# A change to a kernel

A Trainium2 kernel in Tile for eight cores. Each change is traced through the code before it is run; then its result is given, and at the end why.

## The inputs

From the reference program:

~~~python
D_MODEL = 1024
BATCH = 1
SEQ = 256
DEPTH = 1
BLOCK = 128
A_GROUPS = 4
A_GROUP_DIM = 128
A_WIDTH = A_GROUPS * A_GROUP_DIM
B_HEADS = 4
B_QK_DIM = 64
B_V_DIM = 2 * B_QK_DIM
B_QK_WIDTH = B_HEADS * 2 * B_QK_DIM
B_WIDTH = B_HEADS * B_V_DIM
C_HEADS = 8
C_HEAD_DIM = 64
C_WIDTH = C_HEADS * C_HEAD_DIM
N_BRANCHES = 3
GATE_WIDTH = N_BRANCHES * D_MODEL
IN_SPLITS = (A_WIDTH, A_WIDTH, B_QK_WIDTH, B_QK_WIDTH, B_WIDTH, C_WIDTH, C_WIDTH, C_WIDTH, GATE_WIDTH)
IN_WIDTH = 2 * A_WIDTH + 2 * B_QK_WIDTH + B_WIDTH + 3 * C_WIDTH + GATE_WIDTH
N_EXPERTS = 16
N_GROUPS = 4
EXPERTS_PER_GROUP = N_EXPERTS // N_GROUPS
TOP_K = 2
D_FF_EXPERT = 512
EPS = 1e-6
kernel_name = "hybrid_gated_gmlp_diffattn_stickbreak_groupmoe"
_drawn_inputs = setup_float32
def setup_float32(seed: int = 0) -> dict:
    key = jax.random.key(0)
    ks = jax.random.split(key, 20)
    f32 = jnp.float32
    resid = (2 * DEPTH) ** -0.5
    nrm = lambda k, shape, s: jax.random.normal(k, shape, dtype=f32) * s
    return {
        "x": nrm(ks[0], (BATCH, SEQ, D_MODEL), 1.0),
        "norm_mix_gain": 1.0 + nrm(ks[1], (DEPTH, D_MODEL), 0.02),
        "w_in": nrm(ks[2], (DEPTH, D_MODEL, IN_WIDTH), D_MODEL ** -0.5),
        "gmlp_w_s": nrm(ks[3], (DEPTH, A_GROUPS, BLOCK, BLOCK), BLOCK ** -0.5),
        "gmlp_b_s": 1.0 + nrm(ks[4], (DEPTH, A_GROUPS, BLOCK), 0.02),
        "gmlp_v_gain": 1.0 + nrm(ks[5], (DEPTH, A_WIDTH), 0.02),
        "diff_lambda": nrm(ks[6], (DEPTH, 4, B_QK_DIM), 0.1),
        "diff_subln_gain": 1.0 + nrm(ks[7], (DEPTH, B_V_DIM), 0.02),
        "w_up_a": nrm(ks[8], (DEPTH, A_WIDTH, D_MODEL), A_WIDTH ** -0.5),
        "w_up_b": nrm(ks[9], (DEPTH, B_WIDTH, D_MODEL), B_WIDTH ** -0.5),
        "w_up_c": nrm(ks[10], (DEPTH, C_WIDTH, D_MODEL), C_WIDTH ** -0.5),
        "w_out": nrm(ks[11], (DEPTH, D_MODEL, D_MODEL), D_MODEL ** -0.5 * resid),
        "norm_ffn_gain": 1.0 + nrm(ks[12], (DEPTH, D_MODEL), 0.02),
        "router_w": nrm(ks[13], (D_MODEL, N_EXPERTS), D_MODEL ** -0.5),
        "router_bias": nrm(ks[14], (N_EXPERTS,), 0.01),
        "moe_w1": nrm(ks[15], (DEPTH, N_EXPERTS, D_MODEL, D_FF_EXPERT), D_MODEL ** -0.5),
        "moe_w3": nrm(ks[16], (DEPTH, N_EXPERTS, D_MODEL, D_FF_EXPERT), D_MODEL ** -0.5),
        "moe_w2": nrm(ks[17], (DEPTH, N_EXPERTS, D_FF_EXPERT, D_MODEL), D_FF_EXPERT ** -0.5 * resid),
        "final_gain": 1.0 + nrm(ks[18], (D_MODEL,), 0.02),
    }
def setup_float32(seed=0):
    import zlib
    import numpy as np
    out = dict(_drawn_inputs(seed))
    spreads = {}
    factors = {'norm_mix_gain': 2.781,
     'gmlp_b_s': 19.294,
     'gmlp_v_gain': 27.903,
     'final_gain': 24.51,
     'diff_lambda': 5.671,
     'diff_subln_gain': 64.0,
     'norm_ffn_gain': 8.0,
     'router_bias': 4.012}
    for name, (base, spread) in spreads.items():
        noise = np.random.default_rng([zlib.crc32(name.encode()), seed]).standard_normal(out[name].shape)
        drawn = base * np.exp(spread * noise) if base else spread * noise
        out[name] = __import__('jax').numpy.asarray(drawn.astype(out[name].dtype))
    for name, factor in factors.items():
        out[name] = (out[name] * factor).astype(out[name].dtype)
    return out
def setup_inputs():
    return {k: jnp.asarray(v).astype(jnp.bfloat16) for k, v in setup_float32(0).items()}
~~~

## The kernel

This version passes the check below.

~~~python
import math
import ml_dtypes
import numpy as np
import concourse.bass as bass
from concourse import mybir
BF = mybir.dt.bfloat16
F32 = mybir.dt.float32
I32 = mybir.dt.int32
AF = mybir.ActivationFunctionType
OP = mybir.AluOpType
AX = mybir.AxisListType
GRP = [list(range(8))]
ALL = ("core_a", "core_b", "hbm")
PAIR = ("core_a", "core_b")
NEG = -1.0e30
EPS = 1e-6
LAMBDA_INIT = 0.2
DEPTH = 3
WARM0 = 8
NG = (7, 3, 3)
def input_shard_spec():
    return {
        "gmlp_w_s": (None, PAIR, None, None),
        "gmlp_b_s": (None, PAIR, None),
        "gmlp_v_gain": (None, ALL),
        "w_up_a": (None, None, ALL),
        "w_up_b": (None, None, ALL),
        "w_up_c": (None, None, ALL),
        "w_out": (None, None, ALL),
        "router_w": (ALL, None),
        "moe_w1": (None, PAIR, None, "hbm"),
        "moe_w3": (None, PAIR, None, "hbm"),
        "moe_w2": (None, PAIR, "hbm", None),
    }
def _tables():
    bf = ml_dtypes.bfloat16
    i = np.arange(128)
    lt = (i[:, None] < i[None, :]).astype(np.float32)
    sel = np.zeros((128, 64), np.float32)
    for j in range(2):
        sel[i, 32 * j + 16 * j + i % 16] = 1.0
    shared_bf = np.concatenate(
        [
            np.eye(128),
            lt,
            np.ones((128, 128)),
            np.where(lt > 0, 0.0, NEG),
            (i[:, None] <= i[None, :]).astype(np.float32),
            sel,
            -1000.0 * np.eye(128),
        ],
        axis=1,
    ).astype(bf)
    neg4 = np.where(np.arange(4)[None, :] < np.arange(4)[:, None], -1e-20, 0.0).reshape(1, 16)
    shared_f = np.concatenate(
        [
            np.eye(128),
            -(i[:, None] >= i[None, :]).astype(np.float32),
            -np.ones((128, 128)),
            np.broadcast_to(i[None, :] - 1000.0, (128, 128)),
            np.broadcast_to(neg4, (128, 16)),
            (i[:, None] % 32 == i[None, :] % 32).astype(np.float32),
        ],
        axis=1,
    ).astype(np.float32)
    bias = np.zeros((8, 128, 256), np.float32)
    own = np.zeros((8, 128, 64), np.float32)
    thr = np.zeros((8, 128, 4), np.float32)
    for c in range(8):
        slope = 2.0 ** (-2.0 * (c // 2 + 1))
        q = (c % 2) * 128 + i[:, None]
        k = np.arange(256)[None, :]
        bias[c] = np.where(k <= q, -slope * (q - k), NEG)
        t = np.arange(32)
        own[c, 32 * (c % 4) + t, 32 * (c // 4) + t] = 1.0
        thr[c, :, : c // 2] = -1e-20
    mine = np.concatenate([bias, own, thr], axis=2).astype(bf)
    return shared_bf, shared_f, mine.reshape(8 * 128, -1)
def kernel(tc, ins, outs):
    nc = tc.nc
    out = outs[0]
    V, S, G, T = nc.vector, nc.scalar, nc.gpsimd, nc.tensor
    tb_bf, tb_f, tb_mine = _tables()
    d_bf = nc.inline_tensor(tb_bf, name="tbl_bf")
    d_f = nc.inline_tensor(tb_f, name="tbl_f")
    d_mine = nc.inline_tensor(tb_mine, name="tbl_mine")
    NM = tb_mine.shape[1]
    pid = nc.sync.partition_id()
    pidv = nc.vector.partition_id()
    grp_v = pidv // 2
    half_v = pidv % 2
    half_t = nc.tensor.partition_id() % 2
    grp_g = nc.gpsimd.partition_id() // 2
    from contextlib import ExitStack
    with ExitStack() as es:
        es.enter_context(tc.manual_schedule())
        sb = es.enter_context(tc.sbuf_pool(name="sb", bufs=1))
        psb = es.enter_context(tc.psum_pool(name="psb", bufs=8))
        def bank(shape, name, dt=F32):
            return psb.tile(shape, dt, name=name, tag="bank")
        def st(shape, name, dt=F32, tag=None):
            if tag is None:
                return sb.tile(shape, dt, name=name)
            return sb.tile(shape, dt, name=name, tag=tag)
        wz = st([128, 512], "wz", BF)
        V.memset(wz[:], 0.0)
        x_sb = st([128, 2, 1024], "x_sb", BF)
        xin = ins["x"][0].rearrange("(j p) d -> p j d", p=128)
        idt = st([128, 128], "idt", BF)
        idb = idt[:]
        prm1 = st([8, 128], "prm1", BF)
        rg = st([1, 4], "rg", BF)
        nc.sync.dma_start(idb, d_bf[:, 0:128])
        nc.scalar.dma_start(prm1[:], ins["norm_mix_gain"][0].rearrange("(k p) -> k p", p=128))
        nc.sync.dma_start(x_sb[:, 0, :], xin[:, 0, :])
        nc.scalar.dma_start(x_sb[:, 1, :], xin[:, 1, :])
        w_in = ins["w_in"][0].rearrange("(k p) n -> p k n", p=128)
        def load_in(dst, off):
            n = dst.shape[-1]
            nc.sync.dma_start(dst, w_in[:, :, bass.ds(off, n)])
        w_bq = st([128, 8, 128], "w_bq", BF)
        w_bk = st([128, 8, 128], "w_bk", BF)
        w_cqk = st([128, 8, 128], "w_cqk", BF)
        w_v = st([128, 8, 320], "w_v", BF)
        w_g = [st([128, 8, 128], f"w_g{b}", BF) for b in range(3)]
        hd = pid // 2
        load_in(w_bk[:], 1536 + hd * 128)
        load_in(w_bq[:], 1024 + hd * 128)
        load_in(w_v[:, :, 64:192], 2048 + hd * 128)
        load_in(w_v[:, :, 0:64], 512 + pid * 64)
        load_in(w_v[:, :, 192:256], 3584 + pid * 64)
        load_in(w_v[:, :, 256:320], pid * 64)
        mine = st([128, NM], "mine", BF)
        nc.sync.dma_start(mine[:], d_mine[bass.ds(pid * 128, 128), :])
        load_in(w_cqk[:, :, 0:64], 2560 + pid * 64)
        load_in(w_cqk[:, :, 64:128], 3072 + pid * 64)
        ssva = st([128, 8, 2], "ssva")
        cm0 = tc.collective(replica_groups=GRP, shared_outs=[ssva[:]], sems=1)
        c0c = cm0.__enter__()
        cbf = st([128, 832], "cbf", BF)
        nc.gpsimd.dma_start(cbf[:, 128:832], d_bf[:, 128:832])
        ltb, oneb, maskc, leb = (cbf[:, k * 128 : (k + 1) * 128] for k in range(1, 5))
        selb = [cbf[:, 640:672], cbf[:, 672:704]]
        nidb = cbf[:, 704:832]
        prm = st([32, 128], "prm", BF)
        V.memset(prm[:], 0.0)
        ws_sb = st([128, 128], "ws_sb", BF)
        nc.gpsimd.dma_start(ws_sb[:], ins["gmlp_w_s"][0, 0])
        nc.gpsimd.dma_start(prm[8:16, :], ins["norm_ffn_gain"][0].rearrange("(k p) -> k p", p=128))
        nc.gpsimd.dma_start(prm[16:17, :], ins["diff_subln_gain"][:, :])
        nc.gpsimd.dma_start(prm[19:20, :], ins["gmlp_b_s"][0])
        vg = st([128, 64], "vg", BF)
        nc.gpsimd.dma_start(vg[:], ins["gmlp_v_gain"][:, :].broadcast_to([128, 64]))
        lam_sb = st([128, 256], "lam_sb", BF)
        nc.gpsimd.dma_start(lam_sb[:], ins["diff_lambda"][:, :, :].rearrange("a b c -> a (b c)").broadcast_to([128, 256]))
        nc.sync.dma_start(prm[17:18, :], ins["norm_ffn_gain"][:, bass.ds(pid * 128, 128)])
        for b in range(3):
            load_in(w_g[b][:], 4096 + b * 1024 + pid * 128)
        chain = []
        depth = [DEPTH]
        SYNC = mybir.DependencyInfo(mybir.DependencyClass.Sync, mybir.DependencyReason.DATA)
        def bg(dst, src, after=None):
            d = nc.sync.dma_start(dst, src)
            if after is not None:
                tc.add_manual_dep(d.ins, after.ins.name, SYNC, reason="leave the queues to the exchange")
            if len(chain) >= depth[0]:
                tc.add_manual_dep(d.ins, chain[-depth[0]].ins.name, SYNC, reason="few weight loads in flight")
            chain.append(d)
        x_own = st([128, 2, 128], "x_own", BF)
        nc.sync.dma_start(x_own[:], xin[:, :, bass.ds(pid * 128, 128)])
        rw = st([128, 16], "rw", BF)
        nc.sync.dma_start(rw[:], ins["router_w"][:, :])
        cf = st([128, 272], "cf", F32)
        nc.sync.dma_start(cf[:], d_f[:, 384:656])
        iota = cf[:, 0:128]
        neg4 = cf[:, 128:144]
        blk = cf[:, 144:272]
        rb = st([128, 16], "rb", BF)
        nc.sync.dma_start(rb[:], ins["router_bias"][:].unsqueeze(0).broadcast_to([128, 16]))
        w_ac = st([128, 8, 128], "w_ac", BF)
        bg(w_ac[0:64], ins["w_up_a"][0].rearrange("(r p) n -> p r n", p=64))
        bg(w_ac[64:128], ins["w_up_c"][0].rearrange("(r p) n -> p r n", p=64))
        w_ub = st([128, 4, 128], "w_ub", BF)
        bg(w_ub[:], ins["w_up_b"][0].rearrange("(h p) n -> p h n", p=128))
        w_o = st([128, 8, 128], "w_o", BF)
        bg(w_o[:], ins["w_out"][0].rearrange("(r p) n -> p r n", p=128))
        w13 = st([128, 4, 8, 512], "w13", BF)
        w2 = st([128, 4, 2, 1024], "w2", BF)
        fg = st([128, 256], "fg", BF)
        moe = []
        for e in range(4):
            for kh in range(2):
                kr = slice(kh * 4, kh * 4 + 4)
                moe.append((w13[:, e, kr, 0:256], ins["moe_w1"][0, e].rearrange("(k p) f -> p k f", p=128)[:, kr]))
                moe.append((w13[:, e, kr, 256:512], ins["moe_w3"][0, e].rearrange("(k p) f -> p k f", p=128)[:, kr]))
        for e in range(4):
            for f in range(2):
                moe.append((w2[:, e, f], ins["moe_w2"][0, e, f * 128 : (f + 1) * 128, :]))
        for c in range(4):
            moe.append((fg[32 * c : 32 * c + 32, :], ins["final_gain"][256 * c : 256 * c + 256].unsqueeze(0).broadcast_to([32, 256])))
        moe_it = iter(moe)
        def load_moe(n, after=None):
            for _ in range(n):
                p = next(moe_it, None)
                if p is not None:
                    bg(p[0], p[1], after)
                    after = None
        load_moe(NG[0])
        epsc = st([128, 1], "epsc")
        V.memset(epsc[:], EPS)
        onef = st([128, 128], "onef")
        V.memset(onef[:], 1.0)
        nones = st([128, 128], "nones")
        V.memset(nones[:], -1.0)
        nhalf = st([128, 2], "nhalf")
        G.memset(nhalf[:], -0.5)
        idf_t = st([128, 128], "idf")
        idf = idf_t[:]
        def rsqrt(dst, src_ms, n):
            G.tensor_tensor(dst, src_ms, nhalf[:, 0:n], op=OP.pow)
        def keep_warm(n, cols=512, after=None):
            if n:
                wp = bank([128, 512], "wp")
                for i in range(n):
                    m = T.matmul(wp[:, 0:cols], wz[:, 0:128], wz[:, 0:cols], start=True, stop=True)
                    if i == 0 and after is not None:
                        tc.add_manual_dep(m.ins, after.ins.name, mybir.DependencyInfo(mybir.DependencyClass.Sync, mybir.DependencyReason.DATA), reason="keep the array's clock up")
        keep_warm(WARM0)
        wr = bank([128, 128], "wr")
        T.matmul(wr[:], wz[:, 0:128], wz[:, bass.ds(half_t * 128, 128)], start=True, stop=True)
        pp1 = bank([128, 8], "pp1", BF)
        T.transpose(pp1[:], prm1[:], idb[0:8, 0:8])
        gmix_t = st([128, 8], "gmix")
        V.tensor_copy(gmix_t[:], pp1[:])
        gmix = gmix_t[:]
        V.tensor_copy(idf, idb)
        ssx = st([128, 2], "ssx")
        junk = st([128, 1024], "junk", BF)
        junkx = st([128, 1024], "junkx", BF)
        warm = st([128, 1], "warm")
        S.activation(warm[:], epsc[:], AF.Exp)
        S.activation(junk[:], x_sb[:, 0, :], AF.Square, accum_out=ssx[:, 0:1])
        V.scalar_tensor_tensor(junkx[:], x_sb[:, 1, :], 1.0, x_sb[:, 1, :], OP.mult, OP.mult, accum_out=ssx[:, 1:2])
        xh = st([128, 8, 256], "xh", BF)
        xl = st([128, 8, 256], "xl", BF)
        xps = [bank([128, 2, 256], f"xp{q}", BF) for q in range(4)]
        for j in range(2):
            for k in range(8):
                T.transpose(xps[k // 2][:, k % 2, j * 128 : (j + 1) * 128], x_sb[:, j, k * 128 : (k + 1) * 128], idb)
        p_bk = bank([128, 256], "p_bk")
        p_bq = bank([128, 128], "p_bq")
        korder = (0, 2, 1, 3, 4, 6, 5, 7)
        def bq_mm(n):
            k = korder[n]
            for h, xx in enumerate((xh, xl)):
                T.matmul(p_bq[:], w_bq[:, k], xx[:, k, bass.ds(half_t * 128, 128)], start=(h == 0 and n == 0), stop=(h == 1 and n == 7))
        for n, k in enumerate(korder):
            S.activation(xh[:, k], xps[k // 2][:, k % 2], AF.Copy, scale=gmix[:, k : k + 1])
            V.scalar_tensor_tensor(xl[:, k], xps[k // 2][:, k % 2], gmix[:, k : k + 1], xh[:, k], OP.mult, OP.subtract)
            for h, xx in enumerate((xh, xl)):
                T.matmul(p_bk[:], w_bk[:, k], xx[:, k], start=(h == 0 and n == 0), stop=(h == 1 and n == 7))
            if n >= 4:
                bq_mm(n - 4)
        for n in range(4, 8):
            bq_mm(n)
        msx = st([128, 2], "msx")
        G.tensor_scalar(msx[:], ssx[:], 1.0 / 1024, EPS, OP.mult, OP.add)
        rsx = st([128, 2], "rsx")
        rsqrt(rsx[:], msx[:], 2)
        regw = st([1, 2], "regw", BF)
        V.tensor_copy(regw[:, 0:1], wz[0:1, bass.ds(grp_v, 1)])
        dgx = st([128, 2, 128], "dgx")
        for j in range(2):
            G.tensor_scalar(dgx[:, j], idf, rsx[:, j : j + 1], None, OP.mult)
        def proj_T(ps, w, ks=range(8)):
            for k in ks:
                for h, xx in enumerate((xh, xl)):
                    T.matmul(ps, w[:, k], xx[:, k], start=(h == 0 and k == 0), stop=(h == 1 and k == 7))
        rbp = bank([128, 256], "rbp")
        T.matmul(rbp[:], onef[:], dgx[:].rearrange("p j t -> p (j t)"), start=True, stop=True)
        rB = st([128, 256], "rB")
        S.copy(rB[:], rbp[:])
        rq = st([128, 128], "rq")
        V.tensor_scalar(rq[:], rB[:, bass.ds(half_v * 128, 128)], 0.125, None, OP.mult)
        bk = st([128, 256], "bk")
        bq = st([128, 128], "bq")
        V.tensor_tensor(bq[:], p_bq[:], rq[:], op=OP.mult)
        V.tensor_tensor(bk[:], p_bk[:], rB[:], op=OP.mult)
        rB8 = st([64, 256], "rB8")
        G.tensor_scalar(rB8[:], rB[0:64], 0.125, None, OP.mult)
        ntri = st([128, 128], "ntri")
        G.tensor_scalar(ntri[:], ltb, -1.0, None, OP.add)
        G.tensor_copy(regw[:, 1:2], wz[0:1, bass.ds(grp_g, 1)])
        HG = st([128, 4, 2, 128], "HG", BF)
        G.memset(HG[:], 0.0)
        y1 = [st([128, 2, 256], f"y1{c}", BF) for c in range(4)]
        for c in range(4):
            G.memset(y1[c][:], 0.0)
        p_v = [bank([128, 320], f"p_v{j}") for j in range(2)]
        def v_mm(j):
            for k in range(8):
                for h, xx in enumerate((xh, xl)):
                    T.matmul(p_v[j][:], xx[:, k, j * 128 : (j + 1) * 128], w_v[:, k], start=(h == 0 and k == 0), stop=(h == 1 and k == 7))
        va = st([128, 2, 64], "va")
        ug = st([128, 2, 64], "ug")
        vb = st([128, 2, 128], "vb")
        vc = st([128, 2, 64], "vc")
        ssv = st([128, 2], "ssv")
        junk2 = st([128, 64], "junk2")
        v_mm(0)
        sbp = [bank([128, 256], "sbp0"), bank([128, 256], "sbp1")]
        for m in range(2):
            T.matmul(sbp[m][:], bq[64 * m : 64 * m + 64, :], bk[64 * m : 64 * m + 64, :], start=True, stop=False)
        for m in range(2):
            T.matmul(sbp[m][:], idb, mine[:, 0:256], start=False, stop=True)
        wsp = bank([128, 128], "wsp", BF)
        T.transpose(wsp[:], ws_sb[:], idb)
        pp = bank([128, 32], "pp", BF)
        T.transpose(pp[:], prm[:], idb[0:32, 0:32])
        lss = st([128, 2], "lss")
        for m in range(2):
            V.scalar_tensor_tensor(junk2[:], lam_sb[:, m * 128 : m * 128 + 64], 1.0, lam_sb[:, m * 128 + 64 : m * 128 + 128], OP.mult, OP.mult, accum_out=lss[:, m : m + 1])
        V.tensor_scalar(vb[:, 0], p_v[0][:, 64:192], rsx[:, 0:1], None, OP.mult)
        S.activation(vc[:, 0], p_v[0][:, 192:256], AF.Copy, scale=rsx[:, 0:1])
        lex = st([128, 2], "lex")
        S.activation(lex[:], lss[:], AF.Exp)
        nmx = st([128, 2], "nmx")
        ssm = st([128, 2], "ssm")
        eb = [st([128, 256], f"eb{m}") for m in range(2)]
        for m in range(2):
            V.reduce_max(nmx[:, m : m + 1], sbp[m][:], axis=AX.X, negate=True)
            S.activation(eb[m][:], sbp[m][:], AF.Exp, bias=nmx[:, m : m + 1], accum_out=ssm[:, m : m + 1])
        v_mm(1)
        S.activation(warm[:], epsc[:], AF.Gelu_apprx_tanh)
        nlam = st([128, 1], "nlam")
        V.scalar_tensor_tensor(nlam[:], lex[:, 1:2], -LAMBDA_INIT, lex[:, 0:1], OP.add, OP.subtract)
        rsm = st([128, 2], "rsm")
        V.reciprocal(rsm[:], ssm[:])
        c1 = st([128, 1], "c1")
        V.tensor_tensor(c1[:], rsm[:, 1:2], nlam[:], op=OP.mult)
        e1s = st([128, 256], "e1s")
        V.tensor_scalar(e1s[:], eb[1][:], c1[:, 0:1], None, OP.mult)
        ab = st([128, 256], "ab")
        V.scalar_tensor_tensor(ab[:], eb[0][:], rsm[:, 0:1], e1s[:], OP.mult, OP.add)
        p_c = bank([128, 256], "p_c")
        proj_T(p_c[:], w_cqk, range(0, 4))
        abp = bank([128, 2, 128], "abp")
        for kt in range(2):
            T.transpose(abp[:, kt], ab[:, kt * 128 : (kt + 1) * 128], idf)
        proj_T(p_c[:], w_cqk, range(4, 8))
        wsT = st([128, 128], "wsT", BF)
        V.tensor_tensor(wsT[:], wsp[:], leb, op=OP.mult)
        pt = st([128, 32], "pt")
        V.tensor_copy(pt[:], pp[:])
        gffn = st([128, 8], "gffn")
        V.tensor_scalar(gffn[:], pt[:, 8:16], 32.0, None, OP.mult)
        gsub = st([128, 1], "gsub")
        V.tensor_scalar(gsub[:], pt[:, 16:17], 1.0 - LAMBDA_INIT, None, OP.mult)
        for j in range(2):
            S.activation(va[:, j], p_v[j][:, 0:64], AF.Gelu_apprx_tanh, scale=rsx[:, j : j + 1])
        for j in range(2):
            V.scalar_tensor_tensor(junk2[:], va[:, j], 1.0, va[:, j], OP.mult, OP.mult, accum_out=ssv[:, j : j + 1])
        inc0 = c0c.remote_dma_broadcast_einops(ssva[:], ssv[:], remote_sem=c0c.sems[0], repeat="R p f -> S p R f")
        c0c.wait_inc(c0c.sems[0], inc0, acquire=[ssva[:]])
        cm0.__exit__(None, None, None)
        V.tensor_scalar(vb[:, 1], p_v[1][:, 64:192], rsx[:, 1:2], None, OP.mult)
        for j in range(2):
            S.activation(ug[:, j], p_v[j][:, 256:320], AF.Gelu_apprx_tanh, scale=rsx[:, j : j + 1])
        S.activation(vc[:, 1], p_v[1][:, 192:256], AF.Copy, scale=rsx[:, 1:2])
        abT = st([128, 2, 128], "abT")
        V.tensor_copy(abT[:], abp[:])
        S.activation(warm[:], epsc[:], AF.Softplus)
        yA = st([128, 8, 2, 256], "yAC", BF)
        yB = st([128, 8, 2, 128], "yB", BF)
        msv = st([128, 2], "msv")
        V.reduce_sum(msv[:], ssva[:].rearrange("p r j -> p j r"), axis=AX.X)
        msv2 = st([128, 2], "msv2")
        G.tensor_scalar(msv2[:], msv[:], 1.0 / 512, EPS, OP.mult, OP.add)
        rsv = st([128, 2], "rsv")
        rsqrt(rsv[:], msv2[:], 2)
        cm1 = tc.collective(replica_groups=GRP, shared_outs=[yA[0:64], yA[64:128], yB[:]], sems=3)
        c1c = cm1.__enter__()
        sA, sB, sC = c1c.sems
        op_ = bank([128, 128], "op_")
        for kt in range(2):
            T.matmul(op_[:], abT[:, kt], vb[:, kt], start=kt == 0, stop=kt == 1)
        ob = st([128, 128], "ob")
        S.copy(ob[:], op_[:])
        cq = st([64, 256], "cq")
        ck = st([64, 256], "ck")
        V.tensor_tensor(cq[:], p_c[0:64], rB8[:], op=OP.mult)
        V.tensor_tensor(ck[:], p_c[64:128], rB[64:128], op=OP.mult)
        osq = st([128, 128], "osq")
        sso = st([128, 1], "sso")
        V.scalar_tensor_tensor(osq[:], ob[:], 1.0, ob[:], OP.mult, OP.mult, accum_out=sso[:])
        mso = st([128, 1], "mso")
        G.tensor_scalar(mso[:], sso[:], 1.0 / 128, EPS, OP.mult, OP.add)
        rso = st([128, 1], "rso")
        rsqrt(rso[:], mso[:], 1)
        dgo = st([128, 128], "dgo")
        G.tensor_scalar(dgo[:], idf, rso[:, 0:1], None, OP.mult)
        tg = st([128, 3, 256], "tg")
        gf = st([128, 3, 256], "gf")
        p_g = []
        def gate_mm(b, ks=range(8)):
            if len(p_g) <= b:
                p_g.append(bank([128, 256], f"p_g{b}"))
            proj_T(p_g[b][:], w_g[b], ks)
        def gate_ev(b):
            V.tensor_tensor(gf[:, b], p_g[b][:], rB[:], op=OP.mult)
        gate_mm(0, range(0, 2))
        zc = bank([128, 384], "zc")
        MK = dict(stop=True, skip_group_check=True)
        T.matmul(zc[:, 0:256], ck[:, 0:128], cq[:, 0:256], start=True, **MK)
        T.matmul(zc[:, 0:128], idb, maskc, start=False, **MK)
        T.matmul(zc[:, 256:384], ck[:, 128:256], cq[:, 128:256], start=False, **MK)
        T.matmul(zc[:, 256:384], idb, maskc, start=False, **MK)
        sp = st([128, 384], "sp")
        S.activation(sp[:], zc[:], AF.Softplus)
        S.activation(warm[:], epsc[:], AF.Exp)
        vhi = st([128, 2, 64], "vhi", BF)
        vlo = st([128, 2, 64], "vlo", BF)
        for j in range(2):
            V.tensor_scalar(vhi[:, j], va[:, j], rsv[:, j : j + 1], None, OP.mult)
            V.scalar_tensor_tensor(vlo[:, j], va[:, j], rsv[:, j : j + 1], vhi[:, j], OP.mult, OP.subtract)
        gate_mm(0, range(2, 4))
        mxp = bank([128, 2, 64], "mxp")
        for j in range(2):
            T.matmul(mxp[:, j], wsT[:], vhi[:, j], start=True, stop=False)
            T.matmul(mxp[:, j], wsT[:], vlo[:, j], start=False, stop=True)
        mx = st([128, 2, 64], "mx")
        V.tensor_tensor(mx[:], mxp[:], vg[:].unsqueeze(1).broadcast_to([128, 2, 64]), op=OP.mult)
        ya = st([128, 2, 64], "ya")
        V.scalar_tensor_tensor(ya[:], mx[:], pt[:, 19:20], ug[:], OP.add, OP.mult)
        T.matmul(zc[:, 0:256], ntri[:], sp[:, 0:256], start=False, **MK)
        T.matmul(zc[:, 128:256], nones[:], sp[:, 256:384], start=False, **MK)
        T.matmul(zc[:, 256:384], ntri[:], sp[:, 256:384], start=False, **MK)
        ac = st([128, 384], "ac")
        S.activation(ac[:], zc[:], AF.Exp)
        yap = bank([64, 256], "yap")
        for j in range(2):
            T.transpose(yap[:, j * 128 : (j + 1) * 128], ya[:, j], idf)
        ybp = bank([128, 128], "ybp")
        T.matmul(ybp[:], ob[:], dgo[:], start=True, stop=True)
        tA = st([128, 2, 256], "tAC", BF)
        tB = st([128, 2, 128], "tB", BF)
        S.copy(tA[0:64, 0], yap[:])
        V.tensor_tensor(tA[0:64, 1], yap[:], tA[0:64, 0], op=OP.subtract)
        incA = c1c.remote_dma_broadcast_einops(yA[0:64], tA[0:64], remote_sem=sA, repeat="R p h f -> S p R h f")
        S.activation(tB[:, 0], ybp[:], AF.Copy, scale=gsub[:, 0:1])
        V.scalar_tensor_tensor(tB[:, 1], ybp[:], gsub[:, 0:1], tB[:, 0], OP.mult, OP.subtract)
        incB = c1c.remote_dma_broadcast_einops(yB[:], tB[:], remote_sem=sB, repeat="R p h f -> S p R h f")
        ycp = bank([128, 256], "ycp")
        T.matmul(ycp[64:128, 0:128], vc[:, 0], ac[:, 0:128], start=True, stop=True)
        T.matmul(ycp[64:128, 128:256], vc[:, 0], ac[:, 128:256], start=True, stop=False)
        T.matmul(ycp[64:128, 128:256], vc[:, 1], ac[:, 256:384], start=False, stop=True)
        S.copy(tA[64:128, 0], ycp[64:128])
        V.tensor_tensor(tA[64:128, 1], ycp[64:128], tA[64:128, 0], op=OP.subtract)
        incC = c1c.remote_dma_broadcast_einops(yA[64:128], tA[64:128], remote_sem=sC, repeat="R p h f -> S p R h f")
        gate_mm(0, range(4, 8))
        c1c.wait_inc(sA, incA, acquire=[yA[0:64]])
        c1c.wait_inc(sB, incB, acquire=[yB[:]])
        c1c.wait_inc(sC, incC, acquire=[yA[64:128]])
        cm1.__exit__(None, None, None)
        gate_mm(1)
        gate_mm(2)
        hp = [bank([128, 128], f"hp{j}") for j in range(2)]
        for j in range(2):
            T.matmul(hp[j][:], x_own[:, j], idb, start=True, stop=False)
        for b in range(3):
            gate_ev(b)
            S.activation(tg[:, b], gf[:, b], AF.Tanh, scale=0.5)
        rwg = st([128, 16], "rwg")
        V.tensor_scalar(rwg[:], rw[:], pt[:, 17:18], 16.0, OP.mult, OP.mult)
        rb05 = st([128, 16], "rb05")
        V.tensor_scalar(rb05[:], rb[:], 0.5, None, OP.add)
        yM = [st([128, 8, 2, 128], f"yM{j}", BF) for j in range(2)]
        tM = [st([128, 2, 128], f"tM{j}", BF) for j in range(2)]
        cm2 = tc.collective(replica_groups=GRP, shared_outs=[yM[0][:], yM[1][:]], sems=2)
        c2c = cm2.__enter__()
        inc2 = []
        for j in range(2):
            ts_ = slice(j * 128, (j + 1) * 128)
            pA = bank([128, 128], "pA")
            pC = bank([128, 128], "pC")
            pB = bank([128, 128], "pB")
            for hh in range(4):
                for h in range(2):
                    T.matmul(pB[:], w_ub[:, hh], yB[:, 2 * hh + j, h, :], start=(hh == 0 and h == 0), stop=(hh == 3 and h == 1))
            for r in range(8):
                for h in range(2):
                    st_, sp_ = (r == 0 and h == 0), (r == 7 and h == 1)
                    T.matmul(pA[:], w_ac[0:64, r], yA[0:64, r, h, ts_], start=st_, stop=sp_)
                    gi = T.matmul(pC[:], w_ac[64:128, r], yA[64:128, r, h, ts_], start=st_, stop=sp_)
                    if j == 0 and r == 0 and h == 0:
                        load_moe(NG[1], gi)
            mB = st([128, 128], f"mB{j}")
            mA = st([128, 128], f"mA{j}")
            mC = st([128, 128], f"mC{j}")
            V.scalar_tensor_tensor(mB[:], tg[:, 1, ts_], 1.0, pB[:], OP.add, OP.mult)
            V.scalar_tensor_tensor(mA[:], tg[:, 0, ts_], 1.0, pA[:], OP.add, OP.mult)
            V.scalar_tensor_tensor(mC[:], tg[:, 2, ts_], 1.0, pC[:], OP.add, OP.mult)
            V.tensor_tensor(mA[:], mA[:], mB[:], op=OP.add)
            V.tensor_tensor(mA[:], mA[:], mC[:], op=OP.add)
            V.tensor_scalar(tM[j][:, 0], mA[:], 0.5, None, OP.mult)
            V.scalar_tensor_tensor(tM[j][:, 1], mA[:], 0.5, tM[j][:, 0], OP.mult, OP.subtract)
            inc2.append(c2c.remote_dma_broadcast_einops(yM[j][:], tM[j][:], remote_sem=c2c.sems[j], repeat="R p h f -> S p R h f"))
        keep_warm(6)
        for j in range(2):
            c2c.wait_inc(c2c.sems[j], inc2[j], acquire=[yM[j][:]])
        cm2.__exit__(None, None, None)
        hT = st([128, 256], "hT")
        hsq = st([128, 128], "hsq")
        tR = st([128, 2, 17], "tR")
        tH = [st([128, 128], f"tH{j}", BF) for j in range(2)]
        yR = st([128, 9, 2, 17], "yR")
        G.memset(yR[:, 8], 1024.0 * EPS)
        yH = [st([128, 8, 128], f"yH{j}", BF) for j in range(2)]
        cm3 = tc.collective(replica_groups=GRP, shared_outs=[yR[:, 0:8], yH[0][:], yH[1][:]], sems=3)
        c3c = cm3.__enter__()
        sR, sH0, sH1 = c3c.sems
        rp = [bank([128, 16], f"rp{j}") for j in range(2)]
        htp = [bank([128, 128], f"htp{j}") for j in range(2)]
        for j in range(2):
            ts_ = slice(j * 128, (j + 1) * 128)
            for r in range(8):
                for h in range(2):
                    gi = T.matmul(hp[j][:], w_o[:, r], yM[j][:, r, h], start=False, stop=(r == 7 and h == 1))
                    if j == 1 and r == 0 and h == 0:
                        load_moe(NG[2], gi)
            V.tensor_copy(hT[:, ts_], hp[j][:])
            T.transpose(htp[j][:], hT[:, ts_], idf)
            T.matmul(rp[j][:], hT[:, ts_], rwg[:], start=True, stop=True)
            S.activation(hsq[:], htp[j][:], AF.Square, accum_out=tR[:, j, 16:17])
            V.tensor_copy(tR[:, j, 0:16], rp[j][:])
            if j == 0:
                S.copy(tH[0][:], htp[0][:])
                keep_warm(2)
        keep_warm(8)
        keep_warm(40, 32)
        incR = c3c.remote_dma_broadcast_einops(yR[:, 0:8], tR[:], remote_sem=sR, repeat="R p j f -> S p R j f")
        S.copy(tH[1][:], htp[1][:])
        incH = [c3c.remote_dma_broadcast_einops(yH[j][:], tH[j][:], remote_sem=(sH0, sH1)[j], repeat="R p f -> S p R f") for j in range(2)]
        c3c.wait_inc(sR, incR, acquire=[yR[:, 0:8]])
        for j in range(2):
            c3c.wait_inc((sH0, sH1)[j], incH[j], acquire=[yH[j][:]])
        cm3.__exit__(None, None, None)
        LS = st([128, 2], "LS")
        V.reduce_sum(LS[:], yR[:, :, :, 16].rearrange("p r j -> p j r"), axis=AX.X)
        rsh = st([128, 2], "rsh")
        rsqrt(rsh[:], LS[:], 2)
        L = st([128, 2, 16], "L")
        gi = V.reduce_sum(L[:], yR[:, 0:8, :, 0:16].rearrange("p r j f -> p j f r"), axis=AX.X)
        depth[0] = 5
        load_moe(99, gi)
        keep_warm(6, after=gi)
        th = st([128, 2, 16], "th")
        for j in range(2):
            S.activation(th[:, j], L[:, j], AF.Tanh, scale=rsh[:, j : j + 1])
        sel = st([128, 2, 16], "sel")
        gi = V.scalar_tensor_tensor(sel[:], th[:], 0.5, rb05[:].unsqueeze(1).broadcast_to([128, 2, 16]), OP.mult, OP.add)
        lh = st([128, 2, 16], "lh")
        for j in range(2):
            G.tensor_scalar(lh[:, j], L[:, j], rsh[:, j : j + 1], -40.0, OP.mult, OP.max)
        ee = st([128, 2, 16], "ee")
        S.activation(ee[:], lh[:], AF.Exp, scale=-2.0)
        S.activation(warm[:], epsc[:], AF.Silu)
        s8 = sel[:].rearrange("p j (g e) -> p (j g) e", e=4)
        ps6 = st([128, 8, 6], "ps6")
        G.tensor_tensor(ps6[:, :, 3:5], s8[:, :, 0:2], s8[:, :, 2:4], op=OP.add)
        V.tensor_tensor(ps6[:, :, 0:3], s8[:, :, 0:3], s8[:, :, 1:4], op=OP.add)
        V.tensor_tensor(ps6[:, :, 5:6], s8[:, :, 0:1], s8[:, :, 3:4], op=OP.add)
        gs = st([128, 2, 4], "gs")
        V.reduce_max(gs[:].rearrange("p j g -> p (j g)"), ps6[:], axis=AX.X)
        nb = st([128, 2], "nb")
        jk4 = st([128, 2, 4], "jk4")
        for j in range(2):
            V.scalar_tensor_tensor(jk4[:, j], gs[:, j], gs[:, j, bass.ds(grp_v, 1)], mine[:, 320:324], OP.subtract, OP.is_gt, accum_out=nb[:, j : j + 1])
        gm = st([128, 2], "gm", BF)
        V.tensor_scalar(gm[:], nb[:], 0.5, None, OP.is_lt)
        posp = bank([128, 3], "posp")
        for j in range(2):
            T.matmul(posp[:, j : j + 1], ltb, gm[:, j : j + 1], start=True, stop=False)
            T.matmul(posp[:, j : j + 1], nidb, gm[:, j : j + 1], start=False, stop=j == 0)
        T.matmul(posp[:, 1:2], oneb, gm[:, 0:1], start=False, stop=True)
        T.matmul(posp[:, 2:3], oneb, gm[:, 0:1], start=True, stop=False)
        T.matmul(posp[:, 2:3], oneb, gm[:, 1:2], start=False, stop=True)
        keep_warm(2)
        posm = st([128, 3], "posm")
        V.tensor_copy(posm[:], posp[:])
        cnt = st([128, 1], "cnt", I32)
        gown = st([128, 2, 4], "gown", BF)
        def own_gates():
            aff = st([128, 2, 16], "aff")
            dn = st([128, 2, 16], "dn")
            G.tensor_scalar(dn[:], ee[:], 1.0, None, OP.add)
            V.reciprocal(aff[:], dn[:])
            so = st([128, 2, 4], "so")
            G.tensor_copy(so[:], sel[:, :, bass.ds(grp_g * 4, 4)])
            ao = st([128, 2, 4], "ao")
            G.tensor_copy(ao[:], aff[:, :, bass.ds(grp_g * 4, 4)])
            D = st([128, 2, 4, 4], "D")
            V.tensor_tensor(D[:], so[:].unsqueeze(2).broadcast_to([128, 2, 4, 4]), so[:].unsqueeze(3).broadcast_to([128, 2, 4, 4]), op=OP.subtract)
            C = st([128, 2, 16], "C")
            V.tensor_tensor(C[:], D[:].rearrange("p a b c -> p a (b c)"), neg4.unsqueeze(1).broadcast_to([128, 2, 16]), op=OP.is_gt)
            rank = st([128, 8], "rank")
            V.reduce_sum(rank[:], C[:].rearrange("p a (b c) -> p (a b) c", c=4), axis=AX.X)
            wa = st([128, 2, 4], "wa")
            V.scalar_tensor_tensor(wa[:].rearrange("p j e -> p (j e)"), rank[:], 1.5, ao[:].rearrange("p j e -> p (j e)"), OP.is_lt, OP.mult)
            den = st([128, 2], "den")
            V.reduce_sum(den[:], wa[:], axis=AX.X)
            V.tensor_scalar(den[:], den[:], 1e-37, None, OP.max)
            rden = st([128, 2], "rden")
            V.reciprocal(rden[:], den[:])
            for j in range(2):
                V.tensor_scalar(gown[:, j], wa[:, j], rden[:, j : j + 1], None, OP.mult)
        def positions(ps_):
            pos = posm
            if ps_:
                pos = st([128, 2], "pos1")
                V.tensor_scalar(pos[:], posm[:, 0:2], -128.0, None, OP.add)
            P = st([128, 2, 128], f"P{ps_}", BF)
            Pr = st([128, 2, 128], f"Pr{ps_}", BF)
            for j in range(2):
                V.tensor_scalar(Pr[:, j], iota, pos[:, j : j + 1], rsh[:, j : j + 1], OP.is_equal, OP.mult)
            for j in range(2):
                V.tensor_scalar(P[:, j], iota, pos[:, j : j + 1], None, OP.is_equal)
            return P, Pr
        def gather(ps_, Pr, banks=None):
            xg = st([128, 8, 128], f"xg{ps_}", BF)
            for q in range(4):
                xgp = banks[q][:, 0:256].rearrange("p (i t) -> p i t", i=2) if banks else bank([128, 2, 128], "xgp")[:]
                for i in range(2):
                    for j in range(2):
                        T.matmul(xgp[:, i], yH[j][:, 2 * q + i], Pr[:, j], start=j == 0, stop=j == 1)
                if q % 2 == 0:
                    V.tensor_tensor(xg[:, 2 * q : 2 * q + 2], xgp, gffn[:, 2 * q : 2 * q + 2].unsqueeze(2).broadcast_to([128, 2, 128]), op=OP.mult)
                else:
                    for i in range(2):
                        k = 2 * q + i
                        S.activation(xg[:, k], xgp[:, i], AF.Copy, scale=gffn[:, k : k + 1])
            return xg
        def transposed(ps_, P, ptp=None):
            PT = st([128, 2, 128], f"PT{ps_}", BF)
            ptp = ptp or bank([128, 2, 128], "ptp", BF)
            for j in range(2):
                T.transpose(ptp[:, j], P[:, j], idb)
            V.tensor_copy(
                PT[:].rearrange("p j (S i) -> p S j i", S=8),
                ptp[:].rearrange("p h (S j i) -> p (h S) j i", j=2, i=16),
            )
            return PT
        gb = st([128, 4, 128], "gb", BF)
        NB = 96
        NX = 128 - NB
        def up_mm(fp, e, xg):
            for wi in range(2):
                for f in range(2):
                    for k in range(8):
                        o = wi * 256 + f * 128
                        T.matmul(fp[:, wi, f], w13[:, e, k, o : o + 128], xg[:, k, 0:NB], start=k == 0, stop=k == 7)
        def more_slots(xg, P):
            fb = [bank([128, 512], f"fb{i}") for i in range(4)]
            tbk = [bank([128, 2, 128], f"tb{i}", BF) for i in range(2)]
            ex, gx = fb[0], fb[1][:, 0:1]
            for k in range(8):
                for e in range(4):
                    T.matmul(ex[NX * e : NX * e + NX, :], xg[:, k, NB:128], w13[:, e, k], start=k == 0, stop=k == 7)
            for e in range(4):
                for j in range(2):
                    T.matmul(gx[NX * e : NX * e + NX, :], P[:, j, NB:128], gown[:, j, e : e + 1], start=j == 0, stop=j == 1)
            gxs = st([128, 1], "gxs")
            V.tensor_copy(gxs[:], gx)
            sx = st([128, 256], "sx")
            S.activation(sx[:], ex[:, 0:256], AF.Silu)
            hx = st([128, 256], "hx", BF)
            V.scalar_tensor_tensor(hx[:], ex[:, 256:512], gxs[:, 0:1], sx[:], OP.mult, OP.mult)
            for f in range(2):
                T.transpose(tbk[0][:, f], hx[:, f * 128 : (f + 1) * 128], idb)
            for f in range(2):
                V.tensor_copy(HG[:, :, f, NB:128], tbk[0][:, f].rearrange("p (e s) -> p e s", e=4))
            return fb, tbk
        def next_slots(fb, tbk):
            P, Pr = positions(1)
            xg = gather(1, Pr, fb)
            gsp = fb[0][:, 0:4]
            for j in range(2):
                T.matmul(gsp, P[:, j], gown[:, j], start=j == 0, stop=j == 1)
            gsl = st([128, 4], "gsl")
            V.tensor_copy(gsl[:], gsp)
            PT = transposed(1, P, tbk[0])
            hx = []
            for e in range(4):
                fp = fb[e]
                for k in range(8):
                    T.matmul(fp[:], xg[:, k], w13[:, e, k], start=k == 0, stop=k == 7)
                sg = st([128, 256], f"sy{e}")
                S.activation(sg[:], fp[:, 0:256], AF.Silu)
                h = st([128, 256], f"hy{e}", BF)
                V.scalar_tensor_tensor(h[:], fp[:, 256:512], gsl[:, e : e + 1], sg[:], OP.mult, OP.mult)
                htr = tbk[e % 2]
                for f in range(2):
                    T.transpose(htr[:, f], h[:, f * 128 : (f + 1) * 128], idb)
                hT_ = st([128, 2, 128], f"hyT{e}", BF)
                S.copy(hT_[:], htr[:])
                hx.append(hT_)
            yx = st([128, 1024], "yx", BF)
            for q in range(2):
                ygx = fb[q]
                for e in range(4):
                    for f in range(2):
                        T.matmul(ygx[:], hx[e][:, f], w2[:, e, f, q * 512 : (q + 1) * 512], start=(e == 0 and f == 0), stop=(e == 3 and f == 1))
                S.copy(yx[:, q * 512 : (q + 1) * 512], ygx[:])
                for j in range(2):
                    yp = fb[2 + j][:].rearrange("p (c f) -> p c f", c=2)
                    T.matmul(yp, PT[:, j], yx[:, q * 512 : (q + 1) * 512], start=True, stop=True)
                    for c in range(2):
                        V.tensor_copy(y1[2 * q + c][:, j], yp[:, c])
        P0, Pr0 = positions(0)
        V.tensor_copy(cnt[:], posp[:, 2:3])
        xg0 = gather(0, Pr0)
        own_gates()
        ET = mybir.EngineType
        gb = st([128, 4, NB], "gb", BF)
        for e in range(4):
            fp = bank([128, 2, 2, NB], "fp")
            up_mm(fp, e, xg0)
            if e == 0:
                gbp = bank([128, 4, NB], "gbp")
                for i in range(4):
                    for j in range(2):
                        T.matmul(gbp[:, i], gown[:, j, i : i + 1].broadcast_to([128, 128]), P0[:, j, 0:NB], start=j == 0, stop=j == 1)
                S.copy(gb[:], gbp[:])
                PT0 = transposed(0, P0)
                n_own = nc.values_load(cnt[0:1, 0:1], engines=[ET.PE, ET.Activation, ET.DVE], min_val=0, max_val=256)
            if e == 3:
                with tc.If(n_own > NB):
                    fb_, tb_ = more_slots(xg0, P0)
                    with tc.If(n_own > 128):
                        next_slots(fb_, tb_)
            sg = st([128, 2, NB], f"sg{e}", BF)
            S.activation(sg[:], fp[:, 0], AF.Silu)
            hg = HG[:, e, :, 0:NB]
            V.tensor_tensor(hg, fp[:, 1], gb[:, e].unsqueeze(1).broadcast_to([128, 2, NB]), op=OP.mult)
            V.tensor_tensor(hg, hg, sg[:], op=OP.mult)
        S.activation(warm[:], epsc[:], AF.Sqrt)
        z = [st([128, 2, 256], f"z{c}", BF) for c in range(4)]
        y = [st([128, 2, 256], f"y{c}", BF) for c in range(4)]
        yg = [st([128, 256], f"yg{c}", BF) for c in range(4)]
        def down(c, es=range(4), ygp=None):
            ygp = ygp or bank([128, 256], "ygp")
            for e in es:
                for f in range(2):
                    T.matmul(ygp[:], HG[:, e, f], w2[:, e, f, c * 256 : (c + 1) * 256], start=(e == 0 and f == 0), stop=(e == 3 and f == 1))
            return ygp
        def scatter(c):
            yp = [bank([128, 256], f"yp{j}") for j in range(2)]
            T.matmul(yp[1][:], idb, y1[c][:, 1], start=True, stop=False)
            T.matmul(yp[0][:], PT0[:, 0], yg[c][:], start=True, stop=True)
            T.matmul(yp[1][:], PT0[:, 1], yg[c][:], start=False, stop=True)
            V.tensor_tensor(y[c][:, 0], y1[c][:, 0], yp[0][:], op=OP.add)
            S.copy(y[c][:, 1], yp[1][:])
            inc4.append(c4c.remote_dma_broadcast_einops(z[c][:], y[c][:], remote_sem=c4c.sems[c], rearrange="R (S p) j f -> S (R p) j f", sizes={"S": 8}))
        cm4 = tc.collective(replica_groups=GRP, shared_outs=[t[:] for t in z], sems=4)
        c4c = cm4.__enter__()
        inc4 = []
        ygp0 = down(0, range(3))
        ygp1 = down(1, range(3))
        down(0, range(3, 4), ygp0)
        V.tensor_copy(yg[0][:], ygp0[:])
        down(1, range(3, 4), ygp1)
        V.tensor_copy(yg[1][:], ygp1[:])
        ygp2 = down(2)
        S.copy(yg[2][:], ygp2[:])
        scatter(0)
        scatter(1)
        ygp3 = down(3)
        S.copy(yg[3][:], ygp3[:])
        scatter(2)
        scatter(3)
        for c in range(4):
            c4c.wait_inc(c4c.sems[c], inc4[c], acquire=[z[c][:]])
        cm4.__exit__(None, None, None)
        fin = [bank([128, 256], f"fin{c}") for c in range(4)]
        own = [mine[:, 256:288], mine[:, 288:320]]
        fz = st([128, 256], "fz")
        sqf = st([128, 256], "sqf")
        ssf = st([128, 1], "ssf")
        for c in range(4):
            for j in range(2):
                T.matmul(fin[c][32 * c : 32 * c + 32, :], own[j], yH[j][:, 2 * c : 2 * c + 2, :], start=j == 0, stop=False)
        for c in range(4):
            hs = slice(32 * c, 32 * c + 32)
            for j in range(2):
                T.matmul(fin[c][hs, :], selb[j], z[c][:, j], start=False, stop=j == 1)
            S.activation(sqf[hs], fin[c][hs], AF.Square, accum_out=ssf[hs])
            V.tensor_tensor(fz[hs], fin[c][hs], fg[hs], op=OP.mult)
        ssp = bank([128, 1], "ssp")
        T.matmul(ssp[:], blk, ssf[:], start=True, stop=True)
        sd = st([128, 1], "sd")
        S.activation(sd[:], ssp[:], AF.Sqrt, scale=1.0 / 1024, bias=epsc[:])
        fo = st([128, 256], "fo", BF)
        rsf = st([128, 1], "rsf")
        V.reciprocal(rsf[:], sd[:])
        V.tensor_scalar(fo[:, 0:160], fz[:, 0:160], rsf[:, 0:1], None, OP.mult)
        S.activation(fo[:, 160:256], fz[:, 160:256], AF.Copy, scale=rsf[:, 0:1])
        o = st([128, 8, 256], "o", BF)
        ov = out[0].rearrange("(r t) d -> t r d", t=32)
        with tc.collective(replica_groups=GRP, shared_outs=[o[0:64], o[64:128]], sems=2) as cc:
            inc5 = [cc.remote_dma_broadcast_einops(o[h], fo[h], remote_sem=cc.sems[i], repeat="R p f -> S p R f") for i, h in enumerate((slice(0, 64), slice(64, 128)))]
            cc.wait_inc(cc.sems[0], inc5[0], acquire=[o[0:64]])
            cc.wait_inc(cc.sems[1], inc5[1], acquire=[o[64:128]])
        for c in range(4):
            nc.sync.dma_start(ov[:, :, 256 * c : 256 * c + 256], o[32 * c : 32 * c + 32])
~~~

## The check

Each version is built for the chip and then run in the instruction-level simulator with its race detector on. The run must end, and the outputs must be finite and agree with the reference within bounds. A version can fail by a data race, a semaphore race, a deadlock, NaN or inf, wrong values, a read of memory that it has not written, or a refusal by the build. The simulator fills memory that was never written with NaN and refuses most reads of bytes that still belong to an earlier tile. Tile gives a tile its slot at its first write; tiles of one tag take their slots in the order in which the code first writes them, while other ready work may be reordered; a deadlock over slots is found when the kernel is built.

## Change 1, to the kernel above

~~~diff
--- before.py
+++ after.py
@@ -208,9 +208,9 @@
         load_moe(NG[0])
         epsc = st([128, 1], "epsc")
         V.memset(epsc[:], EPS)
-        onef = st([128, 128], "onef")
+        onef = st([128, 128], "onef", BF)
         V.memset(onef[:], 1.0)
-        nones = st([128, 128], "nones")
+        nones = st([128, 128], "nones", BF)
         V.memset(nones[:], -1.0)
         nhalf = st([128, 2], "nhalf")
         G.memset(nhalf[:], -0.5)
@@ -288,7 +288,7 @@
         V.tensor_tensor(bk[:], p_bk[:], rB[:], op=OP.mult)
         rB8 = st([64, 256], "rB8")
         G.tensor_scalar(rB8[:], rB[0:64], 0.125, None, OP.mult)
-        ntri = st([128, 128], "ntri")
+        ntri = st([128, 128], "ntri", BF)
         G.tensor_scalar(ntri[:], ltb, -1.0, None, OP.add)
         G.tensor_copy(regw[:, 1:2], wz[0:1, bass.ds(grp_g, 1)])
         HG = st([128, 4, 2, 128], "HG", BF)
~~~

### Trace

1. The diff has three hunks in two places.
 - `onef` goes from float32 to bfloat16, shape [128, 128], SBUF pool `sb`, default tag; its writer is `V.memset(onef[:], 1.0)`.
 - `nones` changes in the same way; its writer is `V.memset(nones[:], -1.0)`.
 - `ntri` changes in the same way; its writer is `G.tensor_scalar(ntri[:], ltb, -1.0, None, OP.add)`.
 No semaphore, PSUM bank, loop or index changes.

2. Space and addressing. Each tile drops from 512 to 256 bytes per partition, so SBUF use falls by 768 bytes. All slices are whole-tile `[:]`, so no access runs past a shrunken row. Closed by the unchanged shape [128, 128].

3. Are the values still exact? `onef` holds 1.0 and `nones` holds -1.0, both exact in bfloat16. `ltb` is the strict upper mask from `cbf`, 0 or 1; adding -1.0 gives -1 or 0, also exact. So `ntri` holds the same numbers as before, and no rounding enters through these three tiles. The constants cannot be the source of wrong values.

4. Are the writers legal? The memsets are VectorE writes into SBUF, and bfloat16 memsets already occur (`V.memset(wz[:], 0.0)`). The GpSimd op reads bfloat16 from SBUF and writes bfloat16 to SBUF, with no PSUM operand. The Trainium skill's page on PSUM limits narrow VectorE and ScalarE writes only in PSUM; all three targets are in SBUF. Both writers are legal.

5. Are write and read still ordered? The names and bytes are written before use: the memsets precede `rbp`, and the `ntri` op precedes the `zc` matmuls. Tile derives the semaphores from tile accesses, which are the same set. No race or slot cycle arises.

6. Reader of `onef`: `T.matmul(rbp[:], onef[:], dgx[:].rearrange("p j t -> p (j t)"), start=True, stop=True)`. The stationary operand is now bfloat16 [128, 128]. The moving operand is `dgx = st([128, 2, 128], "dgx")`, default float32, [128, 256]. The output is 256 float32 columns, 1024 bytes, inside one bank. The instruction now mixes a 2-byte and a 4-byte operand.

7. Readers of `nones` and `ntri`: `T.matmul(zc[:, 0:256], ntri[:], sp[:, 0:256], ...)`, `T.matmul(zc[:, 128:256], nones[:], sp[:, 256:384], ...)` and `T.matmul(zc[:, 256:384], ntri[:], sp[:, 256:384], ...)`. `sp = st([128, 384], "sp")` is float32. All three are therefore bfloat16 stationary against float32 moving.

8. Is a mixed pair accepted? The instruction reference says weights of float32 are not loaded by a separate load, because the matmul loads those itself; a float32 matmul therefore takes a different weight path from a bfloat16 one. With the change, the stationary side asks for the ordinary path and the moving side for the float32 path. The Trainium skill does not say outright whether this pair is legal.

9. Do the other matmuls mix? `sbp` first uses `bq` and `bk`, both float32, then `idb` and `mine`, both bfloat16. `op_` uses `abT` and `vb`, both float32. `ybp` uses `ob` and `dgo`, both float32. `ycp` uses `vc` and `ac`, both float32. `rp` uses `hT` and `rwg`, both float32. `ssp` uses `blk` and `ssf`, both float32. `posp` uses `ltb` and `gm`, with `gm` explicitly BF. `mxp` uses `wsT` and `vhi`, both BF. Within each instruction the pair always matches, and dtype changes only between instructions accumulating in one bank.

10. Is that matching accidental? `V.tensor_copy(idf, idb)` builds a float32 identity from the bfloat16 one solely for the transposes of the float32 tiles `ab`, `ya` and `hT` and the float32 diagonals; transposes of bfloat16 data use `idb`. The old float32 `ntri` was likewise converted from a bfloat16 mask for the float32 `sp`. The printed lines pay for matching copies, which fits an operand rule that float32 pairs only with float32. The first instruction to breach it is the `rbp` matmul.

11. Weighing. Space, exactness, ordering and the writers close. The remaining exposure is the mixed float32/bfloat16 matmul, met first at `rbp` while the kernel is being built and certain on every schedule. Should the pair be accepted, the numbers would hold, because the constants are exact. The forecast is that the build refuses the kernel at the `rbp` matmul over its operand dtypes.

Verdict before the run: the build refuses it (chance of passing: 14 in 100).

### Result

The version was refused by the build.

~~~text
AssertionError: matmul: lhsT has dtype dt.bfloat16 and rhs dt.float32; when either input is float32 or float32r both must have the same dtype (the compiler back end fails NEFF generation with NCC_IBIR034 "Mixing of 32-bit and non-32-bit Matmult inputs not supported"); tensor_copy one operand into a tile of the other's dtype
~~~

## Trying a fix

Step 6 found this fault, and step 7 its twins. In the message, `lhsT` with `dt.bfloat16` is `onef` and `rhs` with `dt.float32` is `dgx`. NCC_IBIR034 would equally refuse `ntri` and `nones` against `sp`. Each moving operand needs a bfloat16 high and low part.

~~~diff
--- before.py
+++ after.py
@@ -270,7 +270,8 @@
         regw = st([1, 2], "regw", BF)
         V.tensor_copy(regw[:, 0:1], wz[0:1, bass.ds(grp_v, 1)])
-        dgx = st([128, 2, 128], "dgx")
-        for j in range(2):
-            G.tensor_scalar(dgx[:, j], idf, rsx[:, j : j + 1], None, OP.mult)
+        dgx = st([128, 2, 2, 128], "dgx", BF)
+        for j in range(2):
+            G.tensor_scalar(dgx[:, 0, j], idf, rsx[:, j : j + 1], None, OP.mult)
+            V.scalar_tensor_tensor(dgx[:, 1, j], idf, rsx[:, j : j + 1], dgx[:, 0, j], OP.mult, OP.subtract)
         def proj_T(ps, w, ks=range(8)):
             for k in ks:
@@ -278,5 +279,6 @@
                     T.matmul(ps, w[:, k], xx[:, k], start=(h == 0 and k == 0), stop=(h == 1 and k == 7))
         rbp = bank([128, 256], "rbp")
-        T.matmul(rbp[:], onef[:], dgx[:].rearrange("p j t -> p (j t)"), start=True, stop=True)
+        for h in range(2):
+            T.matmul(rbp[:], onef[:], dgx[:, h].rearrange("p j t -> p (j t)"), start=h == 0, stop=h == 1)
         rB = st([128, 256], "rB")
         S.copy(rB[:], rbp[:])
@@ -418,4 +420,7 @@
         sp = st([128, 384], "sp")
         S.activation(sp[:], zc[:], AF.Softplus)
+        spb = st([128, 2, 384], "spb", BF)
+        V.tensor_copy(spb[:, 0], sp[:])
+        V.tensor_tensor(spb[:, 1], sp[:], spb[:, 0], op=OP.subtract)
         S.activation(warm[:], epsc[:], AF.Exp)
         vhi = st([128, 2, 64], "vhi", BF)
@@ -433,7 +438,8 @@
         ya = st([128, 2, 64], "ya")
         V.scalar_tensor_tensor(ya[:], mx[:], pt[:, 19:20], ug[:], OP.add, OP.mult)
-        T.matmul(zc[:, 0:256], ntri[:], sp[:, 0:256], start=False, **MK)
-        T.matmul(zc[:, 128:256], nones[:], sp[:, 256:384], start=False, **MK)
-        T.matmul(zc[:, 256:384], ntri[:], sp[:, 256:384], start=False, **MK)
+        for h in range(2):
+            T.matmul(zc[:, 0:256], ntri[:], spb[:, h, 0:256], start=False, **MK)
+            T.matmul(zc[:, 128:256], nones[:], spb[:, h, 256:384], start=False, **MK)
+            T.matmul(zc[:, 256:384], ntri[:], spb[:, h, 256:384], start=False, **MK)
         ac = st([128, 384], "ac")
         S.activation(ac[:], zc[:], AF.Exp)
~~~

All readers of the three constants now pair bfloat16 with bfloat16. The high and low parts keep about 16 significant bits, as `vhi` and `vlo` do. `dgx` keeps 1024 bytes per partition and `spb` adds 1536, against 768 saved by the change. No PSUM bank or semaphore is added. The main risk is a routing choice near a tie moved by the residual rounding; it looks small. Chance of passing: 88 in 100.

The patched version passed the check.

The run confirms that the pairs are accepted and the outputs stay within bounds; the patched version was not run on a chip. The patch cures the fault for the check and keeps all three bfloat16 constants. It gives up float32 moving values and doubles four matmuls to eight. No run tested `dgx` and `spb` apart. "Each moving operand needs a bfloat16 high and low part" overstates: the rule asks only for matching dtypes.

## Why change 1 failed

The deciding rule comes from the build's message: a matmul with a float32 or float32r input must have both inputs of that one dtype. Exact values do not relax it. Before the change, the three constants took `st`'s default F32, the same default as `dgx` and `sp`, and that alone kept the four matmuls legal.

On a chip. The build refuses this version, so no program exists and nothing reaches a chip.

The trace in hindsight. One count in step 1 is false and bears on nothing: it speaks of three hunks in two places, but the diff has two hunks with three changed tile lines. Steps 6 and 7, which hold, decided the case by setting the new BF tiles beside the float32 moving operands. Step 8 left the pair's legality open, and step 10 inferred the rule from the kernel's matching copies, so that link was a guess until the message settled it. Step 9's list leaves out, among others, `zc`, whose `ck`/`cq` and `idb`/`maskc` pairs match as well. The message names no output tile; step 11's `rbp` is likely, as the first of the four in the code. Its remark that the numbers would hold is about the exact constants; the patched version also rounds the moving values, and its outputs stayed within bounds.

To carry over. When a change alters the dtype of a matmul operand, list every matmul that reads that tile and check the other operand's declared dtype, defaults included: if either is float32 or float32r, both must be the same, however exact the values.
